# A change to a kernel

A Trainium2 kernel in raw Bass. Each change is traced through the code before it is run; then its result is given, and at the end why.

## The inputs

From the reference program:

~~~python
D_MODEL = 1024
BATCH = 1
SEQ = 1024
DEPTH = 1
GRID_W = 64
CTX_LEN = 256
N_BRANCH = 4
CONF_D = 512
CONF_K = 31
SSD_D = 768
SSD_HEADS = 12
SSD_HEAD_DIM = 64
SSD_GROUPS = 4
SSD_HPG = SSD_HEADS // SSD_GROUPS
SSD_STATE = 128
SSD_CONV_K = 3
SSD_CHUNK = 128
SSD_BC = SSD_GROUPS * SSD_STATE
SSD_XBC = SSD_D + 2 * SSD_BC
SSD_PROJ = SSD_D + SSD_XBC + 2 * SSD_HEADS
HY_D = 512
HY_ORDER = 2
HY_SHORT_K = 3
HY_EMB = 33
HY_BANDS = (HY_EMB - 1) // 2
HY_HID = 64
HY_N_FILT = HY_ORDER * 2 * HY_D
HY_MIN_DECAY = math.log(1e-2) / 1.5
HY_MAX_DECAY = math.log(1e-2) / 0.3
SC_D = 512
SC_K = 3
OFF_A = 0
OFF_B = OFF_A + 2 * CONF_D
OFF_C = OFF_B + SSD_PROJ
OFF_D = OFF_C + 3 * HY_D
OFF_G = OFF_D + 3 * SC_D
PROJ_TOTAL = OFF_G + N_BRANCH * D_MODEL
MOE_GROUPS = 4
MOE_EPG = 8
MOE_EXPERTS = MOE_GROUPS * MOE_EPG
MOE_TOP_K = 2
MOE_FF = 512
MOE_BLOCK = 128
DN_ALPHA = (2 * DEPTH) ** 0.25
DN_BETA = (8 * DEPTH) ** -0.25
LN_EPS = 1e-5
F32 = jnp.float32
~~~

The reference program's inputs, by name, type and shape:

~~~text
x: float32 [1, 1024, 1024]
c: float32 [1, 1024]
ctx: float32 [1, 256, 1024]
c_ctx: float32 [1024]
w_mod: float32 [1, 1024, 6144]
b_mod: float32 [1, 6144]
ln_g: float32 [1, 2, 1024]
ln_b: float32 [1, 2, 1024]
w_in: float32 [1, 1024, 10776]
conf_dw_w: float32 [1, 31, 512]
conf_dw_b: float32 [1, 512]
conf_ln_g: float32 [1, 512]
conf_ln_b: float32 [1, 512]
ssd_conv_w: float32 [1, 3, 1792]
ssd_conv_b: float32 [1, 1792]
ssd_a_log: float32 [1, 2, 12]
ssd_dt_bias: float32 [1, 2, 12]
ssd_d: float32 [1, 12]
ssd_norm_g: float32 [1, 768]
hy_short_w: float32 [1, 3, 1536]
hy_short_b: float32 [1, 1536]
hy_w1: float32 [1, 33, 64]
hy_b1: float32 [1, 64]
hy_w2: float32 [1, 64, 64]
hy_b2: float32 [1, 64]
hy_freq: float32 [1, 2, 64]
hy_w3: float32 [1, 64, 2048]
hy_bias: float32 [1, 2, 512]
sc_conv_w: float32 [1, 3, 512]
w_branch_a: float32 [1, 512, 1024]
w_branch_b: float32 [1, 768, 1024]
w_branch_c: float32 [1, 512, 1024]
w_branch_d: float32 [1, 512, 1024]
w_out: float32 [1, 1024, 1024]
rt_group_w: float32 [1, 1024, 4]
rt_group_b: float32 [1, 4]
rt_expert_w: float32 [1, 1024, 32]
rt_expert_b: float32 [1, 32]
ex_w_gate: float32 [1, 32, 1024, 512]
ex_w_up: float32 [1, 32, 1024, 512]
ex_w_down: float32 [1, 32, 512, 1024]
~~~

## The kernel

This version passes the check below. Parts that the changes do not touch are left out, as marked.

~~~python
import math
from contextlib import ExitStack, contextmanager
import numpy as np
import concourse.bass as bass
from concourse import mybir
F32 = mybir.dt.float32
I32 = mybir.dt.int32
ALU = mybir.AluOpType
ACT = mybir.ActivationFunctionType
AX = mybir.AxisListType
P = 128
D = 1024
T = 1024
# ... lines 14 to 16 left out
GRID_W = 64
# ... lines 18 to 32 left out
EXPERTS = MOE_GROUPS * MOE_EPG
# ... lines 34 to 36 left out
BLOCKS = (2 * T + EXPERTS * (P - 1)) // P
SLOTS = BLOCKS + 1
# ... lines 39 to 131 left out
        before, steps = self.start, self.steps
# ... lines 133 to 136 left out
class Ring:
# ... lines 138 to 147 left out
    def load(self, sp, item, slot, src, width=KT * P):
        sp.wait_ge(self.freed, item + 1)
# ... lines 150 to 152 left out
    def done(self, item):
        return item + RING + 1
class Kernel:
    def __init__(self, nc, a, ctx):
# ... lines 157 to 165 left out
        self.blank_parts = SLOTS // 4
# ... lines 167 to 175 left out
    def row(self, name):
        at, end = ROW_AT[name]
        return self.a["rows"][0, at:end].partition_broadcast(P)
# ... lines 179 to 203 left out
def stage_filter_time(k, even, odd, norms):
    nc, a, ring, ps = k.nc, k.a, k.ring, k.ps
    with k.stage("ft") as (sb, sem):
# ... lines 207 to 226 left out
        with nc.Block() as block:
            @block.sync
            def _(sp):
# ... lines 230 to 233 left out
                with sp.Fori(0, mod_items // RING) as j:
                    for slot in range(RING):
                        ring.load(sp, j * RING + base + slot, slot, item(a["w_mod"], j * RING + slot))
# ... lines 237 to 343 left out
def stage_filter_spectrum(k, even, odd, norms):
    nc, a, ring, ps = k.nc, k.a, k.ring, k.ps
    with k.stage("fs") as (sb, sem):
# ... lines 347 to 352 left out
        with nc.Block() as block:
            @block.sync
            def _(sp):
                with sp.Fori(0, 2 * TT // RING) as j:
                    for slot in range(RING):
                        ring.load(sp, j * RING + base + slot, slot, item(a["dft"], j * RING + slot))
# ... lines 359 to 410 left out
def item(array, n):
    return array[bass.ds(n, 1)].rearrange("o p n -> p (o n)")
def host_arrays(x, c, ctx, c_ctx, w_mod, b_mod, ln_g, ln_b, w_in, conf_dw_w, conf_dw_b, conf_ln_g, conf_ln_b,
# ... lines 414 to 433 left out
    rows = np.concatenate([ssd_dt_bias[0].ravel(), ssd_a_log[0].ravel(), ssd_d[0], hy_bias[0].ravel(),
# ... lines 435 to 437 left out
    out = {
        "x": x[0], "xT": x[0].T, "ctxT": ctx[0].T,
        "ccT": np.stack([c[0], c_ctx], 1).reshape(KT, P, 2).transpose(1, 0, 2),
        "cols": cols, "rows": rows,
# ... lines 442 to 455 left out
SCRATCH = {
# ... lines 457 to 460 left out
    "moe": [SLOTS * P, D],
}
def loop_items(eng, n, body):
    with eng.Fori(0, n // RING) as j:
        for q in range(RING):
            body(j, q)
    for q in range(n % RING):
        body(n // RING, q)
def stage_modulate(k):
    nc, a = k.nc, k.a
    with k.stage("um") as (sb, sem):
        x_in, done = sem("x_in"), sem("done")
        with nc.Block() as block:
            @block.scalar
            def _(act):
                for part in range(k.blank_parts):
                    act.dma_start(a["moe"].rearrange("(n p r) d -> n p (r d)", p=P, r=4)[part],
                                  a["zeros"]).then_inc(k.blank, 16)
            @block.sync
            def _(sp):
                sp.dma_start(k.uT[:, :, :], a["xT"].rearrange("(k p) t -> p k t", p=P)).then_inc(x_in, 16)
            @block.vector
            def _(v):
                v.wait_ge(x_in, 16)
# ... lines 485 to 488 left out
def stage_project_conv(k, name, items, n, taps, bias, func, ctx=None, chan_out=None, tok_out=None, tok_sbuf=None):
# ... lines 490 to 496 left out
    with k.stage(name) as (sb, sem):
# ... lines 498 to 508 left out
        with nc.Block() as block:
            @block.sync
            def _(sp):
                loop_items(sp, n, lambda j, q: ring.load(sp, j * RING + base + q, q, item(items, j * RING + q)))
# ... lines 513 to 622 left out
            def _(pool):
                pool.sem_inc(shaped_free, 2)
                pool.sem_inc(turned_free, 2)
                def store(j, q):
# ... lines 627 to 629 left out
                    if chan_out is not None:
                        pool.dma_start(item(chan_out, m), shaped[:, b, :]).then_inc(stored[0][b], 16)
# ... lines 632 to 749 left out
def stage_scan(k, dt, y):
    nc, a, ps = k.nc, k.a, k.ps
    half = SSD_D // 2
    with k.stage("scan") as (sb, sem):
# ... lines 754 to 788 left out
        with nc.Block() as block:
            @block.sync
            def _(sp):
                sp.dma_start(d_row[:, :], k.row("ssd_d")).then_inc(d_in, 16)
                def load_state(c, n, b):
                    sp.wait_ge(buf_free, n + 1)
                    tok = item(a["xbc_tok"], c)
# ... lines 796 to 953 left out
def stage_ssd_norm(k, y, y_bT):
# ... lines 955 to 958 left out
    with k.stage("sn") as (sb, sem):
# ... lines 960 to 963 left out
        with nc.Block() as block:
            @block.sync
            def _(sp):
                loop_items(sp, n, lambda j, q: ring.load(sp, j * RING + base + q, q, item(a["w_z"], j * RING + q)))
# ... lines 968 to 1037 left out
def stage_merge(k, name, branch, gate, yT, kt, merged, first):
    nc, a, ring, ps = k.nc, k.a, k.ring, k.ps
    base = ring.claim(2 * KT)
    with k.stage(name) as (sb, sem):
# ... lines 1042 to 1045 left out
        with nc.Block() as block:
            @block.sync
            def _(sp):
                with sp.Fori(0, KT // 2) as j:
                    for b in range(2):
                        at = j * RING + base + 2 * b
                        ring.load(sp, at, 2 * b, item(a["w_gate"], j * 2 + (gate * KT + b)))
                        ring.load(sp, at + 1, 2 * b + 1, item(a["w_br_" + branch], j * 2 + b), kt * P)
# ... lines 1054 to 1108 left out
def stage_long_conv(k, q_tok, y_cT):
# ... lines 1110 to 1112 left out
    with k.stage("lc") as (sb, sem):
# ... lines 1114 to 1122 left out
        with nc.Block() as block:
            @block.sync
            def _(sp):
                sp.dma_start(bias[:, :, :].rearrange("p o c -> p (o c)"), k.row("hy_bias")).then_inc(bias_in, 16)
                for o in range(orders):
                    for way, table in enumerate(("dft", "idft")):
                        with sp.Fori(0, 2 * TT // RING) as j:
                            for slot in range(RING):
                                at = base + (2 * o + way) * 2 * TT + slot
                                ring.load(sp, j * RING + at, slot, item(a[table], j * RING + slot))
# ... lines 1133 to 1213 left out
def stage_conformer_short(k, y_aT, y_dT):
    nc, a, ring, ps = k.nc, k.a, k.ring, k.ps
    tiles = CONF_D // P
    rows = T // GRID_W
# ... lines 1218 to 1220 left out
    with k.stage("cs") as (sb, sem):
# ... lines 1222 to 1231 left out
        with nc.Block() as block:
            @block.sync
            def _(sp):
                with sp.Fori(0, 2 * tiles // RING) as j:
                    for slot in range(RING):
                        ring.load(sp, j * RING + base_a + slot, slot, item(a["w_conf"], j * RING + slot))
                with sp.Fori(0, 3 * tiles // RING) as j:
                    for slot in range(RING):
                        ring.load(sp, j * RING + base_d + slot, slot, item(a["w_sc"], j * RING + slot))
# ... lines 1241 to 1301 left out
            def _(v):
# ... lines 1303 to 1305 left out
                with v.Fori(0, tiles // 2) as j, ch.turns(j, tiles // 2, 2 * (CONF_K - 1)):
                    for b in range(2):
# ... lines 1308 to 1317 left out
                        for i in others:
                            s = i - centre
                            lo, hi = max(0, -s) * GRID_W, (rows - max(0, s)) * GRID_W
# ... lines 1321 to 1384 left out
def tail_stages(k, merged):
    with ExitStack() as ctx:
        sb = k.resident(ctx)
        rows = sb("mod_rows", [P, 4, D])
        weights, dest = sb("weights", [P, 2, TT]), sb("dest", [P, 2, TT], I32)
        plan = sb("plan", [1, SLOTS + 1], I32)
        with ExitStack() as inner:
            logits = k.resident(inner)("logits", [P, TT, 36])
            stage_output(k, merged, rows, logits)
# ... lines 1394 to 1396 left out
        stage_combine(k, rows, weights, dest)
def stage_output(k, merged, rows, logits):
    nc, a, ps = k.nc, k.a, k.ps
    u = k.uT
    with k.stage("out") as (sb, sem):
# ... lines 1402 to 1406 left out
        w_in, small_in, x_in = sem("w_in"), sem("small_in"), [sem("x_in0"), sem("x_in1")]
# ... lines 1408 to 1411 left out
        with nc.Block() as block:
            @block.sync
            def _(sp):
# ... lines 1415 to 1419 left out
                for t in range(TT):
                    if t >= 2:
                        sp.wait_ge(x_used, t - 1)
                    sp.dma_start(x[:, t % 2, :], a["x"][t * P:(t + 1) * P, :]).then_inc(x_in[t % 2], 16)
# ... lines 1424 to 1474 left out
            def _(act):
                for part in range(4):
                    act.wait_ge(rows_mm, part + 1)
                    nc.scalar.copy(rows[:, part, :], ps[:, 2 * part:2 * part + 2, :].rearrange("p b n -> p (b n)")
# ... lines 1479 to 1487 left out
            def _(v):
# ... lines 1489 to 1494 left out
                for t in range(TT):
# ... lines 1496 to 1499 left out
                    nc.vector.tensor_tensor(s[:, :], ps[:, 2 * b:2 * b + 2, :].rearrange("p b n -> p (b n)"),
                                            rows[:, 0, :], ALU.mult).then_inc(mix_read, 1)
                    v.wait_ge(mix_read, t + 1)
                    v.wait_ge(x_in[b], 16 * (t // 2 + 1))
# ... lines 1504 to 1510 left out
                    ch.step(nc.vector.tensor_tensor(s[:, :], h1[:, b, :], rows[:, 2, :], ALU.mult))
                    ch.wait()
                    nc.vector.tensor_tensor(u[:, t, :], s[:, :], rows[:, 1, :], ALU.add).then_inc(u_ready, 1)
# ... lines 1514 to 1518 left out
def stage_route(k, logits, weights, dest, plan):
    nc, ps = k.nc, k.ps
    E, G = EXPERTS, MOE_GROUPS
    with k.stage("rt") as (sb, sem):
# ... lines 1523 to 1526 left out
        best, which = sb("best", [P, 2, TT]), sb("which", [P, TT])
        hot = sb("hot", [P, 2, TT, E])
        chosen, before = sb("chosen", [P, TT, E]), sb("before", [P, TT, E])
        every, count = sb("every", [P, E]), sb("count", [P, E])
        blocks, scan = sb("blocks", [P, E]), sb("scan", [P, 2, E])
        first, place = sb("first", [P, E]), sb("place", [P, TT, E])
        dest_f, owner, owner_e = sb("dest_f", [P, 2, TT]), sb("owner", [1, SLOTS, E]), sb("owner_e", [1, SLOTS])
# ... lines 1534 to 1540 left out
        with nc.Block() as block:
# ... lines 1542 to 1546 left out
                nc.tensor.matmul(ps[:, 0, 0:TT * E], k.const("before"), chosen[:, :, :].rearrange(flat),
                                 start=False, stop=True)
# ... lines 1549 to 1556 left out
            def _(v):
# ... lines 1558 to 1570 left out
                do(stt(out=cand_g[:, :, :], in0=miss_g[:, :, :], scalar=100.0, in1=to_tiles(iota[:, 0:G], G),
                       op0=ALU.mult, op1=ALU.add))
                do(reduce(group[:, :], cand_g[:, :, :], AX.X, ALU.min))
                do(tt(miss_g[:, :, :], to_tiles(iota[:, 0:G], G), wide(group[:, :], G), ALU.not_equal))
                do(ts(miss_g[:, :, :], miss_g[:, :, :], -BIG, None, ALU.mult))
                by_group = "p t (g e) -> p t g e"
                for t in range(TT):
                    ch.step(tt(own[:, t, :].rearrange("p (g e) -> p g e", g=G),
                               logits[:, t, G:G + E].rearrange("p (g e) -> p g e", g=G),
                               miss_g[:, t, :].unsqueeze(2).broadcast_to([P, G, MOE_EPG]), ALU.add))
                ch.wait()
                for r in range(2):
                    do(reduce(best[:, r, :], own[:, :, :], AX.X, ALU.max))
                    do(tt(miss[:, :, :], own[:, :, :], wide(best[:, r, :], E), ALU.is_lt))
                    do(stt(out=cand[:, :, :], in0=miss[:, :, :], scalar=100.0, in1=to_tiles(iota[:, 0:E], E),
                           op0=ALU.mult, op1=ALU.add))
                    do(reduce(which[:, :], cand[:, :, :], AX.X, ALU.min))
                    do(tt(hot[:, r, :, :], to_tiles(iota[:, 0:E], E), wide(which[:, :], E), ALU.is_equal))
                    if r == 0:
                        do(stt(out=own[:, :, :], in0=hot[:, 0, :, :], scalar=-3 * BIG, in1=own[:, :, :],
                               op0=ALU.mult, op1=ALU.add))
                tt(which[:, :], best[:, 1, :], best[:, 0, :], ALU.subtract).then_inc(d_ready, 1)
                v.wait_ge(d_exp_ready, 1)
                do(ts(top[:, :], which[:, :], 1.0, None, ALU.add))
                do(nc.vector.reciprocal(top[:, :], top[:, :]))
                do(tt(weights[:, 0, :], top[:, :], g_prob[:, :], ALU.mult))
                do(tt(weights[:, 1, :], weights[:, 0, :], which[:, :], ALU.mult))
                do(tt(chosen[:, :, :], hot[:, 0, :, :], hot[:, 1, :, :], ALU.add))
                do(nc.vector.memset(before[:, 0, :], 0.0))
                for t in range(1, TT):
                    do(tt(before[:, t, :], before[:, t - 1, :], chosen[:, t - 1, :], ALU.add))
                tt(every[:, :], before[:, TT - 1, :], chosen[:, TT - 1, :], ALU.add).then_inc(rank_in, 1)
                v.wait_ge(rank_mm, 1)
                do(nc.vector.tensor_copy(count[:, :], ps[:, 1, 0:E]))
                do(ts(blocks[:, :], count[:, :], 0.0, None, ALU.is_gt))
                for n in range(1, TT):
                    do(stt(out=blocks[:, :], in0=count[:, :], scalar=float(n * P), in1=blocks[:, :],
                           op0=ALU.is_gt, op1=ALU.add))
                for n, shift in enumerate((1, 2, 4, 8, 16)):
                    dst = scan[:, n % 2, :]
                    old = blocks[:, :] if n == 0 else scan[:, 1 - n % 2, :]
                    do(nc.vector.tensor_copy(dst[:, 0:shift], old[:, 0:shift]))
                    do(tt(dst[:, shift:E], old[:, shift:E], old[:, 0:E - shift], ALU.add))
                ends = scan[:, 0, :]
                do(tt(first[:, :], ends, blocks[:, :], ALU.subtract))
                do(stt(out=place[:, :, :], in0=to_tiles(first[:, :], E), scalar=float(P),
                       in1=ps[:, 0, 0:TT * E].rearrange("p (t e) -> p t e", e=E), op0=ALU.mult, op1=ALU.add))
                for r in range(2):
                    do(tt(cand[:, :, :], hot[:, r, :, :], place[:, :, :], ALU.mult))
                    do(reduce(dest_f[:, r, :], cand[:, :, :], AX.X, ALU.add))
                do(nc.vector.tensor_copy(dest[:, :, :], dest_f[:, :, :]))
                do(tt(owner[:, :, :], ends[0:1, :].unsqueeze(1).broadcast_to([1, SLOTS, E]),
                      iota[0:1, 0:SLOTS].unsqueeze(2).broadcast_to([1, SLOTS, E]), ALU.is_le))
                do(reduce(owner_e[:, :], owner[:, :, :], AX.X, ALU.add))
                do(ts(owner_e[:, :], owner_e[:, :], float(E - 1), None, ALU.min))
                do(nc.vector.tensor_copy(plan[:, 0:SLOTS], owner_e[:, :]))
                do(nc.vector.tensor_copy(plan[:, SLOTS:SLOTS + 1], ends[0:1, E - 1:E]))
def stage_scatter(k, dest):
    nc, a = k.nc, k.a
    with k.stage("sc") as (sb, sem):
        sent = sem("sent")
        with nc.Block() as block:
            @block.gpsimd
            def _(pool):
                pool.wait_ge(k.blank, 16 * k.blank_parts)
                for t in range(TT):
                    for r in range(2):
                        pool.indirect_dma_start(out=a["moe"], out_offset=bass.IndirectOffsetOnAxis(dest[:, r, t:t + 1], 0),
                                                in_=k.uT[:, t, :], in_offset=None).then_inc(sent, 16)
                pool.wait_ge(sent, 2 * TT * 16)
def stage_experts(k, plan, merged):
    nc, a, ps = k.nc, k.a, k.ps
    with k.stage("ex") as (sb, sem):
        w_g, w_u = sb("w_g", [P, 2, KT, FF]), sb("w_u", [P, 2, KT, FF])
        w_d = merged[:, :, :].rearrange("p (b f) d -> p b f d", b=2)
        x, y = k.uT[:, 0:2, :], k.uT[:, 4:6, :]
        x_chan = k.uT[:, 2:4, :].rearrange("p b (k n) -> p b k n", n=P)
        act_g, hid, hid_chan = sb("act_g", [P, FF]), sb("hid", [P, FF]), sb("hid_chan", [P, FF // P, P])
        g_in, u_in, d_in = ([sem(f"{n}{b}") for b in range(2)] for n in ("g_in", "u_in", "d_in"))
        x_in, y_out = [sem("x_in0"), sem("x_in1")], [sem("y_out0"), sem("y_out1")]
# ... lines 1651 to 1656 stand in the diff
                for b in range(2):
                    with eng.If(j * 2 + b < n):
                        body(j * 2 + b, b, j)
        with nc.Block() as block:
# ... lines 1661 to 1669 stand in the diff
                blocks(sp, body)
# ... lines 1671 to 1689 stand in the diff
                pe.sem_inc(hid_mm, 1)
                def turn_x(b):
                    for kt in range(KT):
                        mm = nc.tensor.transpose(ps[:, 2 + kt // 4, (kt % 4) * P:(kt % 4 + 1) * P],
                                                 x[:, b, kt * P:(kt + 1) * P], k.const("ident"))
                    mm.then_inc(x_mm, 1)
                pe.wait_ge(x_in[0], 16)
                turn_x(0)
                def body(i, b, j):
                    pe.wait_ge(x_ready, i + 1)
                    pe.wait_ge(hid_ready, i + 1)
                    for w, arrived, bank, done in ((w_g, g_in, 0, gate_mm), (w_u, u_in, 1, up_mm)):
                        pe.wait_ge(arrived[b], j * 16 + 16)
                        for kt in range(KT):
                            mm = nc.tensor.matmul(ps[:, bank, :], x_chan[:, b, kt, :], w[:, b, kt, :],
                                                  start=(kt == 0), stop=(kt == KT - 1))
                        mm.then_inc(done, 1)
                    pe.wait_ge(x_in[1 - b], j * 16 + 16 + 16 * b)
                    turn_x(1 - b)
                    pe.wait_ge(hid_ready, i + 2)
                    for f in range(FF // P):
                        mm = nc.tensor.transpose(ps[:, 4, f * P:(f + 1) * P], hid[:, f * P:(f + 1) * P], k.const("ident"))
                    mm.then_inc(hid_mm, 1)
                    pe.wait_ge(hidc_ready, i + 1)
                    pe.wait_ge(d_in[b], j * 16 + 16)
                    pe.wait_ge(y_ready, i + 1)
                    for h, (lo, hi) in enumerate(HALVES):
                        for f in range(FF // P):
                            mm = nc.tensor.matmul(ps[:, 5 + h, :], hid_chan[:, f, :], w_d[:, b, f, lo:hi],
                                                  start=(f == 0), stop=(f == FF // P - 1))
                    mm.then_inc(down_mm, 1)
                blocks(pe, body)
            @block.scalar
            def _(act):
                act.sem_inc(y_ready, 1)
                def x_out(b):
                    nc.scalar.copy(x_chan[:, b, :, :], ps[:, 2:4, :].rearrange("p b (k n) -> p (b k) n", n=P)
                                   ).then_inc(x_ready, 1)
                act.wait_ge(x_mm, 2)
                x_out(0)
                def body(i, b, j):
                    act.wait_ge(gate_mm, i + 1)
                    nc.scalar.activation(act_g[:, :], ps[:, 0, :], ACT.Silu).then_inc(g_ready, 1)
                    act.wait_ge(x_mm, i + 3)
                    x_out(1 - b)
                    act.wait_ge(down_mm, i + 3)
                    act.wait_ge(y_free, i + 1)
                    nc.scalar.copy(y[:, b, :], ps[:, 5:7, :].rearrange("p b n -> p (b n)")).then_inc(y_ready, 1)
                blocks(act, body)
            @block.vector
            def _(v):
                v.sem_inc(hid_ready, 1)
                def body(i, b, j):
                    v.wait_ge(g_ready, i + 1)
                    v.wait_ge(up_mm, i + 1)
                    v.wait_ge(hid_mm, i + 1)
                    nc.vector.tensor_tensor(hid[:, :], act_g[:, :], ps[:, 1, :], ALU.mult).then_inc(hid_ready, 1)
                    v.wait_ge(hid_mm, i + 2)
                    nc.vector.tensor_copy(hid_chan[:, :, :], ps[:, 4, :].rearrange("p (f n) -> p f n", n=P)
                                          ).then_inc(hidc_ready, 1)
                blocks(v, body)
def stage_combine(k, rows, weights, dest):
    nc, a = k.nc, k.a
    with k.stage("cb") as (sb, sem):
        y, h1 = sb("y", [P, 2, 2, D]), sb("h1", [P, 2, D])
        ln_g, ln_b = sb("ln_g", [P, D]), sb("ln_b", [P, D])
        s, res = sb("s", [P, 2, D]), sb("res", [P, 2, D])
        ln = LayerNorm(k, sb, sem, ln_g[:, :], ln_b[:, :])
        small_in, y_in, h_in = sem("small_in"), [sem("y_in0"), sem("y_in1")], [sem("h_in0"), sem("h_in1")]
        dve, y_used, ready, out = sem("dve"), sem("y_used"), sem("ready"), [sem("out0"), sem("out1")]
        with nc.Block() as block:
            @block.sync
            def _(sp):
                sp.dma_start(ln_g[:, :], k.row("ln_g2")).then_inc(small_in, 16)
                sp.dma_start(ln_b[:, :], k.row("ln_b2")).then_inc(small_in, 16)
                for t in range(TT):
                    if t >= 2:
                        sp.wait_ge(y_used, t - 1)
                    sp.dma_start(h1[:, t % 2, :], a["h1"][t]).then_inc(h_in[t % 2], 16)
            @block.gpsimd
            def _(pool):
                for t in range(TT):
                    if t >= 2:
                        pool.wait_ge(y_used, t - 1)
                    for r in range(2):
                        pool.indirect_dma_start(out=y[:, t % 2, r, :], out_offset=None, in_=a["moe"],
# ... lines 1776 to 1786 left out
            def _(v):
                ch = Chain(v, dve)
                v.wait_ge(small_in, 32)
                for t in range(TT):
# ... lines 1791 to 1798 left out
                    ch.step(nc.vector.tensor_tensor(acc, acc, rows[:, 3, :], ALU.mult))
# ... lines 1800 to 1843 left out
~~~

## The check

Each version is built for the chip and then run in the instruction-level simulator with its race detector on. The run must end, and the outputs must be finite and agree with the reference within bounds. A version can fail by a data race, a semaphore race, a deadlock, NaN or inf, wrong values, a read of memory that it has not written, or a refusal by the build. The simulator fills memory that was never written with NaN and refuses most reads of bytes that still belong to an earlier tile.

## Change 1, to the kernel above

~~~diff
--- before.py
+++ after.py
@@ -1651,6 +1651,7 @@
         gate_mm, up_mm, x_mm, hid_mm, down_mm = (sem(n) for n in ("gate_mm", "up_mm", "x_mm", "hid_mm", "down_mm"))
         y_free, x_ready, g_ready, hid_ready, hidc_ready, y_ready = (sem(n) for n in (
             "y_free", "x_ready", "g_ready", "hid_ready", "hidc_ready", "y_ready"))
+        rows = a["moe"].rearrange("(s p) d -> s p d", p=P)
         def blocks(eng, body):
             n = eng.value_load(plan[0:1, SLOTS:SLOTS + 1], min_val=0, max_val=BLOCKS)
             with eng.Fori(0, SLOTS // 2) as j:
@@ -1661,9 +1662,13 @@
             @block.sync
             def _(sp):
                 sp.sem_inc(down_mm, 2)
+                sp.dma_start(x[:, 0, :], a["moe"][0:P, :]).then_inc(x_in[0], 16)
                 def body(i, b, j):
                     e = sp.value_load(plan[0:1, bass.ds(i, 1)], min_val=0, max_val=EXPERTS - 1)
                     sp.wait_ge(down_mm, i + 1)
+                    after = nc.s_assert_within(i + 1, 1, SLOTS - 1, skip_runtime_bounds_check_because=(
+                        "the body runs for i < number of blocks <= BLOCKS < SLOTS only"))
+                    sp.dma_start(x[:, 1 - b, :], item(rows, after)).then_inc(x_in[1 - b], 16)
                     for dst, name, s in ((w_g, "ex_g", g_in), (w_u, "ex_u", u_in), (w_d, "ex_d", d_in)):
                         src = a[name][bass.ds(e, 1)].rearrange("o (k p) f -> p (o k) f", p=P)
                         sp.dma_start(dst[:, b, :, :], src).then_inc(s[b], 16)
@@ -1671,19 +1676,12 @@
             @block.gpsimd
             def _(pool):
                 pool.sem_inc(y_free, 2)
-                pool.dma_start(x[:, 0, :], a["moe"][0:P, :]).then_inc(x_in[0], 16)
-                rows = a["moe"].rearrange("(s p) d -> s p d", p=P)
                 def body(i, b, j):
-                    pool.wait_ge(x_mm, i + 1)
-                    after = nc.s_assert_within(i + 1, 1, SLOTS - 1, skip_runtime_bounds_check_because=(
-                        "the body runs for i < number of blocks <= BLOCKS < SLOTS only"))
-                    pool.dma_start(x[:, 1 - b, :], item(rows, after)).then_inc(x_in[1 - b], 16)
                     pool.wait_ge(y_ready, i + 2)
                     pool.dma_start(item(rows, i), y[:, b, :]).then_inc(y_out[b], 16)
                     pool.wait_ge(y_out[b], j * 16 + 16)
                     pool.sem_inc(y_free, 1)
                 blocks(pool, body)
-                pool.wait_ge(x_in[0], 16)
             @block.tensor
             def _(pe):
                 pe.sem_inc(x_mm, 1)
~~~

### Trace

1. The diff, hunk by hunk.
 - Hunk 1 defines `rows`, a view of `a["moe"]`, at stage level.
 - Hunk 2 gives the sync queue the load of `x[:, 0, :]` on `x_in[0]`. In its loop it adds the load of `x[:, 1 - b, :]` from row block `i + 1` on `x_in[1 - b]`, behind `sp.wait_ge(down_mm, i + 1)`.
 - Hunk 3 removes both loads from the gpsimd queue, with `pool.wait_ge(x_mm, i + 1)` and the closing `pool.wait_ge(x_in[0], 16)`.

2. Names and operands. `rows` is defined before any engine block uses it. `after` reaches `i + 1`, at most BLOCKS, and SLOTS is BLOCKS + 1, so the row block stays inside "moe". Both loads are plain copies from DRAM to SBUF with no cast, which the Trainium skill's DMA page assigns to the sync queue. The build has no evident reason to refuse.

3. Who reads the bytes being overwritten? `turn_x(b)` reads `x[:, b, ...]` and increments `x_mm`. From `pe.sem_inc(x_mm, 1)`, the turn of tile 0 brings it to 2, tile 1 to 3, and tile m to m + 2. The load in trip i overwrites the slot of tile i - 1, whose turn gives `x_mm` = i + 1. The removed wait named exactly that value.

4. What does `down_mm` give instead? `sp.sem_inc(down_mm, 2)` starts it at 2, and trip m of the tensor engine brings it to m + 3. The wait for i + 1 is therefore met by the down matmul of trip i - 2, if that trip exists. In the middle, at i = 6, it waits for 7, from trip 4. Trip 4 ran `turn_x(1)` for tile 5 before its down matmuls, and matmuls complete in program order, so the reader of slot 1 is done. The last trip n - 1 stands likewise on trip n - 3. The substitution holds for i >= 2.

5. Trip i = 0: the wait is for 1, the value is 2, and the target is `x[:, 1, :]` with tile 1. No earlier tile of this stage has used slot 1, so the open wait harms nothing.

6. Trip i = 1: b = 1, the wait is for 2, and `sp.sem_inc(down_mm, 2)` alone meets it. The load writes tile 2 into `x[:, 0, :]`. Its required predecessor is `turn_x(0)` before the tensor loop, which brings `x_mm` to 2. Does any other wait on sync supply that order? Between the first load and this one stand only the value loads of `plan`, `wait_ge(down_mm, 1)`, `wait_ge(down_mm, 2)` and the issue of four DMAs. None of them waits on `x_in[0]` or `x_mm`. The weight loads do not block the queue either, since issue does not wait for completion. The order is missing.

7. Two pairs of accesses are therefore unordered. The first load writes `x[:, 0, :]`, and so does the load of tile 2; the DMA page says that descriptors on one queue may finish writing out of order and that only the completion semaphore orders them. The transposes of `turn_x(0)` read `x[:, 0, :]` after `pe.wait_ge(x_in[0], 16)` while the load of tile 2 may be writing it. Trip 1 does execute: 2048 assignments need at least 16 blocks, so n is at least 2.

8. A second consequence falls on `x_in[0]`. Both loads raise it by 16 and may be in flight together, so `pe.wait_ge(x_in[0], 16)` can be met by a mixture of their increments. This comes from the same missing wait.

9. Remaining places. The store writes `item(rows, i)` after `y_ready` reaches i + 2; that chain runs through the turn of tile i, which waited for its load. The later load reads block i + 1, a different block. The value of y is guarded by `y_free`, which stays on gpsimd. The dropped `pool.wait_ge(x_in[0], 16)` guarded no store, and every tile loaded by a trip is awaited by `pe.wait_ge(x_in[1 - b], ...)`. No cycle appears: sync waits only for `down_mm`, of trips already supplied with weights and x.

10. Weighing. The two credits on `down_mm` fit two fresh weight slots, but slot 0 of x is already occupied by tile 0 before the loop. At i = 1 the load of tile 2 is unordered with both the first load and the transposes of tile 0, on every schedule. The shared count on `x_in[0]` is the runner-up, since the later DMA's writes precede its increments. Wrong values would be a downstream effect. The forecast is a data race on `x[:, 0, :]`.

Verdict before the run: it fails with a data race (chance of passing: 4 in 100).

### Result

The version failed with a data race.

~~~text
RaceCondition: Single-core race (core 0)
WRITE(sb_uT) without proper synchronization with prior op READ(sb_uT) which is PE instruction #4253, but this WRITE is only synchronized with PE instructions through #4252. The current op is SDMA packets on HWDGE queue of SP (qSPDynamicHW) engines 0,1,2,3,4,5,6,7,8,9,10,11,12,13,14,15 (#349 on engine 0).
Prior Instruction I-8155 :  PE Matmult wait:S[ex_x_in0]>=16 out=[dt.float32@ps_set+1024:[[4096, 128], [1, 128]]] in=[dt.float32@sb_consts_set:[[609, 128], [1, 128]], dt.float32@sb_uT_set:[[8192, 128], [1, 128]]] start_tensor_calc=True stop_tensor_calc=True is_transpose=True tile_size=(128, 128) tile_position=(0, 0) 
Current Instruction I-8079 :  SP DMACopy out=[dt.float32@sb_uT_set:[[8192, 128], [1, 1024]], R64[SP_bcreg0_lo:SP_bcreg0_hi]] in=[dt.float32@moe_set:R[SP_tmp_8077][[1024, 128], [1, 1024]], R64[SP_bcreg0_lo:SP_bcreg0_hi]] queue=qSPDynamicHW mode=Copy oob_is_err=True cce_op=AluOpType.bypass single_packet=False ant_dge_precooked=True  update:S[ex_x_in0]+=16
~~~

## Trying a fix

Steps 6 and 7 found it: I-8079 is the looped load writing slot 0 on `ex_x_in0`, I-8155 the first transpose of `turn_x(0)`; SP knows PE only through #4252, not #4253. Restoring the `x_mm` wait on sync supplies the missing order and orders both loads.

~~~diff
--- before.py
+++ after.py
@@ -1667,4 +1667,5 @@
                     e = sp.value_load(plan[0:1, bass.ds(i, 1)], min_val=0, max_val=EXPERTS - 1)
                     sp.wait_ge(down_mm, i + 1)
+                    sp.wait_ge(x_mm, i + 1)
                     after = nc.s_assert_within(i + 1, 1, SLOTS - 1, skip_runtime_bounds_check_because=(
                         "the body runs for i < number of blocks <= BLOCKS < SLOTS only"))
~~~

At i = 1 sync now waits for `x_mm` = 2, after `turn_x(0)` and hence after the first load landed; this also separates the counts on `x_in[0]`. For later trips the turn precedes the awaited down matmul, so no cycle arises: the first turn needs only the load before the loop. The remaining risk is the dropped closing wait on gpsimd, but the tensor engine still awaits every load, so success is likely. Chance of passing: 92 in 100.

The patched version passed the check.

The run confirms the one added wait; the patched version was not run on a chip. It cures the fault and keeps both loads on sync. For i >= 2 the wait on `x_mm` adds no order beyond `down_mm`; it decides trip 1 alone. There the weight loads queued behind it now also wait for `turn_x(0)`, an overlap given up. The printed lines show no second place to mend.

## Why change 1 failed

The rule comes from the code and the Trainium skill's DMA page: engines and DMAs are ordered by semaphores, and a queue does not order a later DMA's reads or writes after an earlier DMA's writes. Before the change `pool.wait_ge(x_mm, i + 1)` protected these lines: in trip 1 it asked for 2, a count that only `turn_x(0)` supplies. A chip could therefore transpose bytes of tile 2 in place of tile 0 (not run).

The trace in hindsight. The forecast was right. Steps 4 and 6 decided it and hold: the substitution is sound from i = 2, and the credit of 2 on `down_mm` alone meets the wait of trip 1. The result names the read against the later load; that this is trip 1 follows from the code. The overlap of the two loads and the mixed count of step 8 are not named by the result. Both follow from the code and the DMA page, since increments of the later load are ordered neither after the wait for 16 nor after the increments it counts. The patched version has neither, because its wait on `x_mm` implies that the first load completed.

To carry over. When a wait on a buffer's reader is replaced by a wait on a later semaphore, on the same queue or another, compute that semaphore's initial credit for the first trips: credits sized for one buffer can open the wait while another buffer is already occupied.
